# A change to a kernel

A Trainium2 kernel in Tile. Each change is traced through the code before it is run; then its result is given, and at the end why.

## The inputs

From the reference program:

~~~python
D_MODEL = 1024
BATCH = 1
SEQ = 2048
DEPTH = 1
DEC_BATCH = 1
DEC_SEQ = 256
PAST_LEN = 128
MIX_WIDTH = D_MODEL
MLA_HEADS = 8
QK_NOPE_DIM = 64
QK_ROPE_DIM = 32
V_HEAD_DIM = 64
Q_LORA_RANK = 256
KV_LORA_RANK = 128
KV_A_DIM = KV_LORA_RANK + QK_ROPE_DIM
QK_HEAD_DIM = QK_NOPE_DIM + QK_ROPE_DIM
MLA_WIDTH = MLA_HEADS * V_HEAD_DIM
ROPE_THETA = 10000.0
Q_BLOCK = 128
SSD_HEADS = 8
SSD_HEAD_DIM = 64
SSD_WIDTH = SSD_HEADS * SSD_HEAD_DIM
SSD_GROUPS = 2
HEADS_PER_GROUP = SSD_HEADS // SSD_GROUPS
D_STATE = 128
D_CONV = 5
CHUNK = 128
CONV_DIM = SSD_WIDTH + 2 * SSD_GROUPS * D_STATE
D_IN_PROJ = Q_LORA_RANK + KV_A_DIM + SSD_WIDTH + CONV_DIM + 2 * SSD_HEADS
IN_SPLITS = [Q_LORA_RANK,
             Q_LORA_RANK + KV_A_DIM,
             Q_LORA_RANK + KV_A_DIM + SSD_WIDTH,
             Q_LORA_RANK + KV_A_DIM + SSD_WIDTH + CONV_DIM]
D_FF = -(-8 * D_MODEL // (3 * 256)) * 256
EPS = 1e-6
kernel_name = 'hymba_mla_ssd_bidir_encoder'
~~~

## The kernel

This version passes the check below. Parts that the changes do not touch are left out, as marked.

~~~python
import math
from collections import deque
from contextlib import ExitStack
import numpy as np
import concourse.bass as bass
import concourse.tile as tile
from concourse import mybir
from concourse._compat import with_exitstack
F32 = mybir.dt.float32
F32R = mybir.dt.float32r
I32 = mybir.dt.int32
AF = mybir.ActivationFunctionType
# ... lines 13 to 15 left out
DRAM = bass.MemoryType.DRAM
P = 128
D = 1024
KD = D // P
NH = 8
NOPE, ROPE, VD = 64, 32, 64
QKD = NOPE + ROPE
QL, KVL = 256, 128
SH, SP, NG, NST = 8, 64, 2, 128
SW = SH * SP
# ... lines 26 to 28 left out
NF = FF // P
# ... lines 30 to 35 left out
def hymba_kernel(ctx: ExitStack, tc: tile.TileContext, io, seqs, dbg=None):
    nc = tc.nc
    T = sum(x.shape[0] for x, _ in seqs)
    NT = T // P
    tile_src, tile_dst, tile_pos, seq_tiles = [], [], [], []
    for x, y in seqs:
        first = len(tile_src)
        n = x.shape[0] // P
        seq_tiles.append((first, n))
        for i in range(n):
            tile_src.append(x[i * P:(i + 1) * P, :])
            tile_dst.append(y[i * P:(i + 1) * P, :])
            tile_pos.append(i)
    def blocks(size):
        out = []
        for first, n in seq_tiles:
            for i in range(0, n, size):
                out.append((first + i, min(size, n - i)))
# ... lines 54 to 56 left out
    base = ctx.enter_context(tc.tile_pool(name="base", bufs=1))
    mixer = ExitStack()
    const = mixer.enter_context(tc.tile_pool(name="const", bufs=1))
    dram = ctx.enter_context(tc.tile_pool(name="dram", bufs=1, space=DRAM))
    later = []
    def cload(name, shape, src, pool=const, now=False):
        t = pool.tile(shape, F32, name=name)
        later.append(lambda: nc.sync.dma_start(t, src))
        if now:
            later.pop()()
        return t
    ident = cload("ident", [P, P], io["c_mats"][:, 0, :], base, True)
    g_attn = cload("g_attn", [P, KD], io["attn_norm_g"], now=True)
    cm = cload("cm", [P, 5, P], io["c_mats"][:, 1:, :])
    m_le, m_gt, m_ge, m_lt, m_one = (cm[:, i, :] for i in range(5))
    g_ffn = cload("g_ffn", [P, KD], io["ffn_norm_g"], base)
    g_q = cload("g_q", [P, 2], io["q_a_norm_g"])
    g_kv = cload("g_kv", [P, 1], io["kv_a_norm_g"])
    cw = cload("cw", [P, KD, NTAP], io["conv_w"])
    cb = cload("cb", [P, KD], io["conv_b"])
    rows = cload("rows", [P, 40], io["c_rows"].to_broadcast([P, 40]))
    dtb, alog, dskip = rows[:, 0:16], rows[:, 16:32], rows[:, 32:40]
    dtall = const.tile([P, NT, 16], F32, name="dtall")
# ... lines 80 to 86 stand in the diff
    d_off = dram.tile([4, 2 * NT, SH, P], F32, name="d_off")
    d_x2 = [dram.tile([P, D], F32, name=f"d_x2{i}") for i in range(NT)]
    def f(t):
        return t.bitcast(F32)
    def pool(stack, name, bufs, **kw):
        return stack.enter_context(tc.tile_pool(name=name, bufs=bufs, reuse_waits="tile", **kw))
    def mm3(ps, wh, wl, xh, xl, start, stop):
        nc.tensor.matmul(ps, wh, xh, start=start, stop=False)
        nc.tensor.matmul(ps, wh, xl, start=False, stop=False)
        nc.tensor.matmul(ps, wl, xh, start=False, stop=stop)
    def split_w(hi, lo, raw, eng="pool"):
        if eng == "pool":
            nc.gpsimd.tensor_scalar(hi, raw, 1.0, 0.0, op0=ALU.mult, op1=ALU.add)
        elif eng == "act":
            nc.scalar.activation(hi, raw, AF.Copy)
        else:
            nc.vector.tensor_copy(hi, raw)
        nc.vector.tensor_tensor(lo, raw, f(hi), op=ALU.subtract)
    def split_ps(hi, lo, ps, g=None):
        if g is None:
            nc.scalar.activation(hi, ps, AF.Copy)
            nc.vector.tensor_tensor(lo, ps, f(hi), op=ALU.subtract)
        else:
            nc.scalar.activation(hi, ps, AF.Copy, scale=g)
            nc.vector.scalar_tensor_tensor(lo, ps, g, f(hi), op0=ALU.mult, op1=ALU.subtract)
    def rsqrt(pool, ss, n, width, name):
        ms = pool.tile([P, n], F32, name="rs_ms", tag="rs_ms")
        y = pool.tile([P, n], F32, name="rs_y", tag="rs_y")
        u = pool.tile([P, n], F32, name="rs_u", tag="rs_u")
        nc.vector.tensor_scalar(ms, ss, 1.0 / width, EPS, op0=ALU.mult, op1=ALU.add)
        nc.vector.tensor_scalar(y.bitcast(I32), ms.bitcast(I32), -0.5, MAGIC, op0=ALU.mult, op1=ALU.add)
        for _ in range(3):
            nc.vector.scalar_tensor_tensor(u, y, -0.5, y, op0=ALU.mult, op1=ALU.mult)
            nc.vector.tensor_tensor(u, u, ms, op=ALU.mult)
            nc.vector.scalar_tensor_tensor(y, u, 1.5, y, op0=ALU.add, op1=ALU.mult)
        return y
    banks = pool(ctx, "banks", 1, space=PSUM)
    cycles = {"m": ["ma", "mb"], "t": ["ta", "ta", "tb"]}
    def bank(tag):
        if tag in cycles:
            cycles[tag].append(cycles[tag].pop(0))
            tag = cycles[tag][-1]
        return banks.tile([P, 512], F32, name=f"bank_{tag}", tag=tag, bufs={"ma": 2, "mb": 2, "ta": 2, "tb": 1, "o": 1}[tag])
    hpool = ExitStack()
    hp = pool(hpool, "h", 2, side="right")
    with ExitStack() as ph:
# ... lines 133 to 135 left out
        sb = pool(ph, "a_sb", 2)
# ... lines 137 to 141 left out
        def load_w(dst_hi, dst_lo, src, n):
            raw = sb.tile([P, 2, 512], F32, name="raw", tag="kq", bufs=5)
# ... lines 144 to 146 left out
        def x_rows(t0, nt, room=None):
            ss = sb.tile([P, nt], F32, name="ss", tag="ss")
# ... lines 149 to 168 left out
        def rope(src, nh, pos, name):
# ... lines 170 to 176 left out
            nc.gpsimd.tensor_tensor(a, v, cosb, op=ALU.mult)
            nc.gpsimd.tensor_tensor(b, v, sinb, op=ALU.mult)
            nc.gpsimd.tensor_tensor(v[:, :, 0, :], a[:, :, 0, :], b[:, :, 1, :], op=ALU.subtract)
            nc.gpsimd.tensor_tensor(v[:, :, 1, :], a[:, :, 1, :], b[:, :, 0, :], op=ALU.add)
        def latent(t0, i, hT, ssl):
            hT, c = hT[i // 2], slice(i % 2 * P, (i % 2 + 1) * P)
            ps = bank("m")
            for k in range(KD):
                mm3(ps[:, :WA], hT[:, 0, k, c], hT[:, 1, k, c], wa[:, 0, k, :], wa[:, 1, k, :], k == 0, k == KD - 1)
            lat = sb.tile([P, WA], F32, name="lat", tag="lat", bufs=4)
            nc.scalar.activation(lat, ps[:, :WA], AF.Copy)
            junk2 = sb.tile([P, QL], F32, name="junk2", tag="junk2", bufs=1)
            nc.scalar.activation(junk2, lat[:, :QL], AF.Square, accum_out=ssl[:, 0, i:i + 1])
            nc.scalar.activation(junk2[:, :KVL], lat[:, QL:QL + KVL], AF.Square, accum_out=ssl[:, 1, i:i + 1])
            nc.vector.tensor_copy(dtall[:, t0 + i, :], lat[:, QL + KVL + ROPE:])
            rope(lat[:, QL + KVL:QL + KVL + ROPE].rearrange("p (h r) -> p h r", h=1), 1, tile_pos[t0 + i], "k")
            return lat
        def gate(t0, i, hT):
            hT, c = hT[i // 2], slice(i % 2 * P, (i % 2 + 1) * P)
            ps = bank("m")
            for k in range(KD):
                mm3(ps, hT[:, 0, k, c], hT[:, 1, k, c], wz[:, 0, k, :], wz[:, 1, k, :], k == 0, k == KD - 1)
            z = sb.tile([P, SW], F32, name="z", tag="z")
            nc.scalar.activation(z, ps, AF.Silu)
            nc.sync.dma_start(d_z[t0 + i], z)
        def latent_turn(t0, nt, lats, ssl):
            n = nt * P
            rq = rsqrt(sb, ssl[:, 0, :], nt, QL, "q")
            rk = rsqrt(sb, ssl[:, 1, :], nt, KVL, "k")
            for i in range(nt):
                nc.vector.tensor_scalar(lats[i][:, :QL], lats[i][:, :QL], rq[:, i:i + 1], None, op0=ALU.mult)
                nc.vector.tensor_scalar(lats[i][:, QL:QL + KVL], lats[i][:, QL:QL + KVL], rk[:, i:i + 1], None, op0=ALU.mult)
            lT = sb.tile([P, 2, 3, 512], F32R, name="lT", tag="lT", bufs=1)
            for j in (2, 0, 1):
                ps = bank("t")
                for i in range(nt):
                    nc.tensor.transpose(ps[:, i * P:(i + 1) * P], lats[i][:, j * P:(j + 1) * P], ident)
                split_ps(lT[:, 0, j, :n], lT[:, 1, j, :n], ps[:, :n], g_q[:, j:j + 1] if j < 2 else g_kv[:, 0:1])
            ps = bank("t")
            for i in range(nt):
# ... lines 217 to 223 stand in the diff
            ps = bank("m")
            c = slice(p * P, (p + 1) * P)
            mm3(ps[:, :n], wk[:, 0, 0, c], wk[:, 1, 0, c], lT[:, 0, 2, :n], lT[:, 1, 2, :n], True, True)
            ks = sb.tile([P, 2, 512], F32R, name="kq", tag="kq", bufs=5)
            split_ps(ks[:, 0, :n], ks[:, 1, :n], ps[:, :n])
            nc.sync.dma_start(d_k[p][:, :, t0 * P:t0 * P + n], f(ks)[:, :, :n])
        def vals(t0, i, lT):
            c = slice(i * P, (i + 1) * P)
            ps = bank("m")
            mm3(ps, lT[:, 0, 2, c], lT[:, 1, 2, c], wk[:, 0, 1, :], wk[:, 1, 1, :], True, True)
# ... lines 234 to 237 left out
        def queries(t0, i, lT, qs):
            c = slice(i * P, (i + 1) * P)
            q = sb.tile([P, NH, QKD], F32, name="q", tag="q", bufs=4)
            for j in range(2):
                ps = bank("m")
                s = slice(j * 384, (j + 1) * 384)
                for k in range(2):
                    mm3(ps[:, :384], lT[:, 0, k, c], lT[:, 1, k, c], wq[:, 0, k, s], wq[:, 1, k, s], k == 0, k == 1)
                nc.scalar.activation(q[:, j * 4:(j + 1) * 4, :], ps[:, :384].rearrange("p (h d) -> p h d", h=4), AF.Copy, scale=SCALE)
            rope(q[:, :, NOPE:], NH, tile_pos[t0 + i], "q")
            qs[i] = q
        def query_turn(t0, nt, qs, h):
            n = nt * P
            ps = bank("t")
            for i in range(nt):
                nc.tensor.transpose(ps[:QKD, i * P:(i + 1) * P], qs[i][:, h, :], ident)
            qst = sb.tile([P, 2, 512], F32R, name="kq", tag="kq", bufs=5)[:QKD]
            split_ps(qst[:, 0, :n], qst[:, 1, :n], ps[:QKD, :n])
            nc.sync.dma_start(d_q[h][:, :, t0 * P:t0 * P + n], f(qst)[:, :, :n])
        def load_pair(w, src, n, k):
            load_w(w[:, 0, k:k + 2, :], w[:, 1, k:k + 2, :], src[:, k:k + 2, :], n)
        def load_rest():
            for k in range(0, KD, 2):
                load_pair(wz, io["w_z"], SW, k)
            load_w(wk[:, 0], wk[:, 1], io["w_kv"], 512)
            for j in range(2):
                s = slice(j * 384, (j + 1) * 384)
                load_w(wq[:, 0, :, s], wq[:, 1, :, s], io["w_q"][:, :, s], 384)
        bl = blocks(4)[::-1]
        with tc.manual_schedule(engines={mybir.EngineType.DVE}):
            room = sb.tile([P, 3, D], F32, name="room", tag="lT", bufs=1) if bl[0][1] < 4 else None
            xs, hT = x_rows(*bl[0], room), new_hT(bl[0][1])
            for k in range(0, KD, 2):
                load_pair(wa, io["w_a"], WA, k)
                x_turn(xs, bl[0][1], hT, k)
                x_turn(xs, bl[0][1], hT, k + 1)
        load_rest()
        for job in later:
            job()
        todo = deque()
        for b, (t0, nt) in enumerate(bl):
# ... lines 279 to 284 stand in the diff
            for i in range(nt):
                lats.append(latent(t0, i, hT, ssl))
                for _ in range(4 if i else 0):
                    if todo:
                        todo.popleft()()
            while todo:
                todo.popleft()()
            if nxt:
                for j, t in enumerate(hT):
                    nc.sync.dma_start(d_hT[t0 + 2 * j], f(t))
                xs = x_rows(*nxt)
            gates = deque(lambda i=i: gate(t0, i, hT) for i in range(nt))
            for i in range(nt // 2 if b else nt):
                gates.popleft()()
            lT = latent_turn(t0, nt, lats, ssl)
            qs = {}
            work = [lambda i=i: queries(t0, i, lT, qs) for i in range(nt)]
            work += [lambda p=p: keys(t0, nt, lT, p) for p in range(NH // 2)]
            work += [lambda i=i: vals(t0, i, lT) for i in range(nt)]
            if nxt:
                while gates:
                    gates.popleft()()
                hT = new_hT(nxt[1])
                turns = [lambda k=k: x_turn(xs, nxt[1], hT, k) for k in range(KD)]
            else:
                turns = []
                work[nt + 2:nt + 2] = gates
            for i, job in enumerate(work):
                job()
                if i < len(turns):
                    turns[i]()
            for job in turns[len(work):]:
                job()
            todo.extend(lambda h=h, t0=t0, nt=nt, qs=qs: query_turn(t0, nt, qs, h) for h in range(NH))
        while todo:
            todo.popleft()()
    dpool = pool(mixer, "decays", 1)
    dfs, dtd, dec, dts, coarse, fine, off = (dpool.tile([P, 2, NT, SH], F32, name=m) for m in ("dfs", "dtd", "dec", "dts", "coarse", "fine", "off"))
    dsplit = dpool.tile([P, 2, NT, SH], F32, name="dsplit")
    av = dpool.tile([P, 16], F32, name="av")
    with ExitStack() as ph:
        st = pool(ph, "b_st", 2)
        wps = [pool(ph, f"b_w{i}", 1) for i in range(3)]
        wx = [wps[(j + 4) // 5].tile([P, 2, KD, P], F32R, name=f"wx{j}") for j in range(KD)]
        def soften():
# ... lines 330 to 332 left out
            nc.vector.tensor_scalar(av, av, -1.0, None, op0=ALU.mult)
            u, e, s, s2, w = (t.rearrange("p d c h -> p (d c h)").rearrange("p (c h) -> p c h", h=16) for t in (dfs, dtd, dec, coarse, fine))
            nc.vector.tensor_tensor(u, dtall, bc(dtb), op=ALU.add)
            nc.vector.tensor_scalar(e, u, -1.0, None, op0=ALU.mult)
            nc.vector.tensor_tensor(e, e, u, op=ALU.min)
            nc.scalar.activation(e, e, AF.Exp)
            nc.vector.tensor_scalar(s, e, 2.0, None, op0=ALU.add)
            nc.vector.reciprocal(s, s)
            nc.vector.tensor_tensor(s, s, e, op=ALU.mult)
            nc.vector.tensor_tensor(s2, s, s, op=ALU.mult)
            nc.vector.tensor_scalar(w, s2, 2.0 / 17, None, op0=ALU.mult)
            for c in (15, 13, 11, 9, 7, 5, 3):
                nc.vector.scalar_tensor_tensor(w, w, 2.0 / c, s2, op0=ALU.add, op1=ALU.mult)
            nc.vector.scalar_tensor_tensor(w, w, 2.0, s, op0=ALU.add, op1=ALU.mult)
            nc.vector.scalar_tensor_tensor(u, u, 0.0, w, op0=ALU.max, op1=ALU.add)
            da = e
            nc.vector.tensor_tensor(da, u, bc(av), op=ALU.mult)
            for d in range(2):
                nc.vector.tensor_copy(dts[:, d], u[:, :, d * SH:(d + 1) * SH])
                nc.vector.tensor_copy(dsplit[:, d], da[:, :, d * SH:(d + 1) * SH])
            nc.vector.tensor_scalar(coarse, dsplit, GRID, None, op0=ALU.add)
            nc.vector.tensor_scalar(coarse, coarse, -GRID, None, op0=ALU.add)
            nc.vector.tensor_tensor(fine, dsplit, coarse, op=ALU.subtract)
# ... lines 356 to 361 stand in the diff
        bl = blocks(BT)
        n = BT * P
        starts = {a for a, _ in seq_tiles}
        X, Y, H = {}, {}, {}
        def load_h(b):
            t0, nt = bl[b]
            H[b] = hp.tile([P, 2, KD, n], F32R, name="hT", tag="hT")
            nc.sync.dma_start(f(H[b]), d_hT[t0])
        H.update(enumerate(hT))
        for j in range(KD):
            raw = st.tile([P, KD, P], F32, name="rawx", tag="rawx")
            nc.sync.dma_start(raw, io["w_x"][:, j])
            c = slice(j * P, (j + 1) * P)
# ... lines 375 to 381 stand in the diff
                for k in range(KD):
                    mm3(ps[:, jj, :], wx[j + jj][:, 0, k, :], wx[j + jj][:, 1, k, :], H[b][:, 0, k, :], H[b][:, 1, k, :], k == 0, k == KD - 1)
            nc.scalar.activation(X[b][:, j:j + 2, 2:n + 2], ps, AF.Copy)
        def last(b):
            return b + 1 == len(bl) or bl[b + 1][0] in starts
        def halo(b, j):
            c = slice(j, j + 2)
            if bl[b][0] in starts:
                nc.gpsimd.memset(X[b][:, c, 0:2], 0.0)
            else:
                nc.scalar.activation(X[b][:, c, 0:2], X[b - 1][:, c, n:n + 2], AF.Copy)
                nc.scalar.activation(X[b - 1][:, c, n + 2:n + 4], X[b][:, c, 2:4], AF.Copy)
            if last(b):
                nc.gpsimd.memset(X[b][:, c, n + 2:n + 4], 0.0)
        def conv(b, j):
            t0, nt = bl[b]
            if j == 0:
                Y[b] = sb.tile([P, KD, n], F32, name="Y", tag="Y")
            x, y = X[b], Y[b]
            for j in (j, j + 1):
                nc.scalar.activation(y[:, j, :], x[:, j, 0:n], AF.Identity, bias=cb[:, j:j + 1], scale=cw[:, j, 0:1])
                for t in range(1, NTAP):
                    nc.vector.scalar_tensor_tensor(y[:, j, :], x[:, j, t:t + n], cw[:, j, t:t + 1], y[:, j, :], op0=ALU.mult, op1=ALU.add)
            if j == KD - 1:
# ... lines 406 to 415 left out
        for d, m in enumerate((m_gt, m_lt)):
            nc.vector.tensor_scalar(never[:, d], m, -2.0 ** 100, None, op0=ALU.mult)
        for d in range(2):
            r = mp.tile([P, SH, P], F32R, name=f"rows{d}")
            o = mp.tile([P, P], F32R, name=f"offs{d}")
            raw = sb.tile([P, SH + 1, P], F32, name="rk", tag="Y")
# ... lines 422 to 425 left out
        def load_rows(c):
            for d in range(2):
                r, o = fix[d]
                for q in range(3):
                    at = (0, 8, 32)[q]
                    nc.sync.dma_start(f(r)[at:at + SH], d_cum[q, d * NT + c, :SH * SH * P].rearrange("(h x l) -> h x l", h=SH, l=P))
                for q in range(4):
                    at = (16, 24, 40, 48)[q]
# ... lines 434 to 490 left out
        def scan(c, y, w, xs, bt, yo, xd):
# ... lines 492 to 496 left out
            old = state["s"]
            if old is not None:
                po = bank("tb")
# ... lines 500 to 502 left out
                to = mp.tile([P, SH, SP], F32, name="to", tag="to")
                nc.vector.tensor_tensor(to, po.rearrange("p (h d) -> p h d", h=SH), hb(dfs, 0, c), op=ALU.mult)
                nc.gpsimd.tensor_tensor(yo, yo, to, op=ALU.add)
            for d in range(2):
                po = bank("tb")
# ... lines 508 to 510 left out
                ns = sb.tile([P, SW], F32, name=f"ns{d}", tag=f"ns{d}")
# ... lines 512 to 541 left out
        for b in range(nb + 2):
            parts = {}
            if 0 <= b - 2 < nb:
                t0, nt = bl[b - 2]
                ys = [Y[b - 2][:, :, i * P:(i + 1) * P] for i in range(nt)]
            else:
                nt, ys = 0, []
# ... lines 549 to 574 left out
    mla = {}
    for t0, nt in blocks(4):
        t = mpool.tile([P, nt, SW], F32, name=f"mla{t0}")
        mla.update({t0 + i: t[:, i:i + 1, :] for i in range(nt)})
        mla[t0, nt] = t
    HF = NF // 2
    d_B = {m: dram.tile([P, HF, 512], F32, name=f"d_B{m}") for m in (4, 5, 6, 7)}
    def block_sums():
        for j in range(HF):
            top, low = (op.tile([P, D], F32, name="o", tag="o") for _ in range(2))
            nc.sync.dma_start(top, io["w_down"][j])
            nc.sync.dma_start(low, io["w_down"][j + HF])
            yield
            b11, b12, b21, b22 = top[:, :512], top[:, 512:], low[:, :512], low[:, 512:]
            for m, out, x, y in ((5, b11, b12, b11), (7, b12, b22, b12), (6, b22, b22, b11), (4, b21, b21, b22)):
                nc.gpsimd.tensor_tensor(out, x, y, op=ALU.subtract)
                yield
                nc.sync.dma_start(d_B[m][:, j], out)
    G = 3
    W = G * P
    assert NT % (2 * G) == 0
    order = [c for c, _ in falling(1)]
    parts = [(order[i:i + G], order[i + G:i + 2 * G]) for i in range(0, NT, 2 * G)]
    kv0 = pool(mixer, "c_kv0", 1)
    small = pool(mixer, "d_s", 2)
    w0p = pool(mixer, "d_w0", 1)
    ends = {a + m - 1 for a, m in seq_tiles}
    bst, wo, mix = {}, {}, {}
    def load_wo(k, home):
        wo[k] = home.tile([P, 2, D], F32R, name=f"wo{k}")
        raw = op.tile([P, D], F32, name="o", tag="o")
        nc.sync.dma_start(raw, io["w_out"][:, k, :])
        split_w(wo[k][:, 0], wo[k][:, 1], raw, "pool" if k % 2 else "act")
    def mix_tiles():
        a = kv0.tile([P, 9, SW], F32, name="mixk", tag="k")
        b = kv0.tile([P, NT * P], F32, name="mixv", tag="v")
        mix["y"], mix["z"], mix["sc"] = ([a[:, i, :] for i in r] for r in ((0, 1, 2), (3, 4), (5, 6)))
        mix["g"] = a[:, 7], a[:, 8]
        mix["nsb"], mix["to"] = ([b[:, i * SW:(i + 1) * SW] for i in r] for r in ((0, 1), (2,)))
        mix["ct"] = [b[:, 3 * SW + i * NG * P:3 * SW + (i + 1) * NG * P] for i in range(2)]
        nc.sync.dma_start(mix["g"][0], io["mix_g"][:, :SW].to_broadcast([P, SW]))
        nc.sync.dma_start(mix["g"][1], io["mix_g"][:, SW:].to_broadcast([P, SW]))
    def nxt(name):
        mix[name].append(mix[name].pop(0))
        return mix[name][-1]
    def hbd(a, c):
# ... lines 621 to 666 stand in the diff
                held.append(turn.popleft()())
                if not hold:
                    release()
            while len(prod) > LAG or (prod and not more):
                prod.popleft()()
                if not more:
# ... lines 673 to 685 stand in the diff
            nc.sync.dma_start(f(v), d_v[:, h, :].rearrange("(t p) d -> p t d", p=P))
            return k, v
        def block(h, k, v, t0, nt, s0, sn):
            n = nt * P
# ... lines 690 to 704 stand in the diff
                mm3(ps[:, :m * P], q[:, 0, c], q[:, 1, c], k[:, 0, kk], k[:, 1, kk], True, True)
                nc.vector.tensor_reduce(mx[:, j:j + 1], ps[:, :m * P], axis=AX.X, op=ALU.max, negate=nch == 1)
                return ps
# ... lines 708 to 720 stand in the diff
                    if j == min(1, nch - 1):
                        release()
                        while tail:
                            tail.popleft()()
                    if 2 <= j < nch - 1 or j == 2 == nch - 1:
                        step()
                if nch == 1:
                    step()
                    weight(i, 0, pss[0], mx[:, 0:1])
                    step()
                    continue
                nc.vector.tensor_reduce(mx[:, nch:nch + 1], mx[:, :nch], axis=AX.X, op=ALU.max, negate=True)
                bias = mx[:, nch:nch + 1]
                for j in range(nch - 1):
                    if j < 2:
                        step()
                    weight(i, j, pss[j], bias)
                tail.append(lambda i=i, ps=pss[-1], bias=bias: weight(i, nch - 1, ps, bias))
                step(hold=True)
            po = [None]
            def turned(kt):
# ... lines 742 to 747 stand in the diff
            def product(kt, pT):
                if kt == 0:
                    po[0] = bank("o")
                nc.tensor.matmul(po[0][:, :n], v[:, s0 + kt, :], pT[:, 0, :n], start=kt == 0, stop=False)
                nc.tensor.matmul(po[0][:, :n], v[:, s0 + kt, :], pT[:, 1, :n], start=False, stop=kt == sn - 1)
                if kt == sn - 1:
                    finish()
            def finish():
                ot = lp.tile([P, 512], F32, name="ot", tag="ot")
                nc.scalar.activation(ot[:, :n], po[0][:, :n], AF.Copy)
                late.append((count[0] + 2, lambda: turned_back(ot)))
            def turned_back(ot):
                ri = sb.tile([P, 4, 1], F32, name="ri", tag="ri")
                if nch > 1:
                    nc.vector.tensor_reduce(ri[:, :nt], rs[:, :nt], axis=AX.X, op=ALU.add)
                    nc.vector.reciprocal(ri[:, :nt], ri[:, :nt])
                else:
                    nc.vector.reciprocal(ri[:, :nt], rs[:, :nt])
                ps = bank("t").rearrange("p (i t d) -> p i t d", i=4, t=2)
                for i in range(nt):
                    nc.tensor.transpose(ps[:, i], ot[:, i * P:(i + 1) * P], ident)
                lo = sb.tile([P, 4, VD], F32, name="lo", tag="lo", bufs=1)
                nc.scalar.activation(lo[:, :nt], ps[:, :nt, 1, :], AF.Copy)
                nc.vector.tensor_tensor(lo[:, :nt], ps[:, :nt, 0, :], lo[:, :nt], op=ALU.add)
                nc.gpsimd.tensor_tensor(mla[t0, nt][:, :, h * VD:(h + 1) * VD], lo[:, :nt], ri[:, :nt].to_broadcast([P, nt, VD]), op=ALU.mult)
            for kt in range(sn):
                turn.append(lambda kt=kt: turned(kt))
        work = [(h, s0 + o, min(4, sn - o), s0, sn) for h in range(NH) for s0, sn in seq_tiles for o in list(range(0, sn, 4))[::-1 if h == NH - 1 else 1]]
        heads = {}
        def next_block():
            h, *rest = work.pop(0)
            if h not in heads:
                heads[h] = load_head(h)
            block(h, *heads[h], *rest)
# ... lines 782 to 803 stand in the diff
                step()
    hbs = [pool(ctx, "e_hb0", 1, side="right")]
    H, first_xs = {}, {}
    def columns_of(s, half, xs):
        h = hbs[half].tile([P, KD, W], F32, name=f"hB{half}", tag="hB")
        for k in range(KD):
            ps = bank(("tb", "o")[k % 2])
            for i in range(G):
                nc.tensor.transpose(ps[:, i * P:(i + 1) * P], xs[i][:, k * P:(k + 1) * P], ident)
            nc.scalar.activation(h[:, k, :], ps[:, :W], AF.Copy, scale=g_ffn[:, k:k + 1])
# ... lines 814 to 820 stand in the diff
            for part, src in enumerate((mla[c][:, 0, :], y)):
                ps = bank("t").rearrange("p (k n) -> p k n", k=4)
                for k in range(4):
                    nc.tensor.transpose(ps[:, k, :], src[:, k * P:(k + 1) * P], ident)
                split_ps(mT[:, 0, part * 4:part * 4 + 4, :], mT[:, 1, part * 4:part * 4 + 4, :], ps)
            return mT
        def project(c, mT):
            xt = mp.tile([P, D], F32, name="xr", tag="xr")
            nc.sync.dma_start(xt, tile_src[c])
            for half in range(2):
                s = slice(half * 512, (half + 1) * 512)
                ps = bank("m")
                for k in range(KD):
                    mm3(ps, mT[:, 0, k, :], mT[:, 1, k, :], wo[k][:, 0, s], wo[k][:, 1, s], k == 0, k == KD - 1)
                nc.vector.tensor_tensor(xt[:, s], ps, xt[:, s], op=ALU.add)
            nc.sync.dma_start(d_x2[c], xt)
            if c in order[:2 * G]:
                xn = op.tile([P, D], F32, name="o", tag="o")
                ss = sb.tile([P, 1], F32, name="ss5", tag="ss5")
                nc.scalar.activation(xn, xt, AF.Square, accum_out=ss)
                r = rsqrt(sb, ss, 1, D, "g")
                nc.vector.tensor_scalar(xn, xt, r, None, op0=ALU.mult)
                first_xs[c] = xn
            if c == order[G]:
# ... lines 845 to 851 stand in the diff
            if 0 <= i - 2 < NT:
                mTs[i - 2] = turned(order[i - 2], ys.pop(i - 2))
            if 0 <= i - 3 < NT:
                project(order[i - 3], mTs.pop(i - 3))
    mixer.close()
    HK = KD // 2
    hbs.append(pool(ctx, "e_hb1", 1, side="right"))
    MS = (1, 2, 6, 5, 3, 7, 4)
    d_A = {(m, s): dram.tile([P, HF, G, P], F32, name=f"d_A{m}_{s}") for m in MS for s in range(len(parts))}
    with ExitStack() as ph:
        rp = pool(ph, "e_raw", 3)
        u1 = pool(ph, "e_u1", 1)
        wp = pool(ph, "e_w", 8)
        up = pool(ph, "e_u", 1)
        tp = pool(ph, "e_t", 2)
        gp = pool(ph, "e_g", 1)
        sb = pool(ph, "e_sb", 2)
        def normed(tiles):
            xs = []
            for c in tiles:
                if c in first_xs:
                    xs.append(first_xs.pop(c))
                    continue
                xt = op.tile([P, D], F32, name="o", tag="o")
                nc.sync.dma_start(xt, d_x2[c])
                ss = sb.tile([P, 3], F32, name="ss3", tag="ss3")
                for half in range(2):
                    junk = tp.tile([P, 512], F32, name="junk4", tag="S1")
                    nc.scalar.activation(junk, xt[:, half * 512:(half + 1) * 512], AF.Square, accum_out=ss[:, half:half + 1])
                nc.vector.tensor_tensor(ss[:, 2:3], ss[:, 0:1], ss[:, 1:2], op=ALU.add)
                r = rsqrt(sb, ss[:, 2:3], 1, D, "f")
                nc.vector.tensor_scalar(xt, xt, r[:, 0:1], None, op0=ALU.mult)
                xs.append(xt)
# ... lines 885 to 887 left out
        def split(dst, src):
            nc.scalar.activation(dst[:, 0], src, AF.Copy)
            nc.vector.tensor_tensor(dst[:, 1], src, f(dst)[:, 0], op=ALU.subtract)
# ... lines 891 to 915 left out
        def weights(s, j, m, u):
            if m == 1:
                raw = rp.tile([P, 2, KD, P], F32, name="rawf", tag="rawf")
                nc.sync.dma_start(raw, io["w_gu"][u, :, j::HF])
                raws[u] = raw, None
            raw, s1 = raws[u]
# ... lines 922 to 950 left out
        X, Z, V, C = {}, {}, {}, {}
        def new(name, bufs=1):
            return gp.tile([P, W], F32, name=name, tag=name, bufs=bufs)
        def taken(name, u, ps):
# ... lines 955 to 1013 left out
        for i, (s, j, m, u) in enumerate(groups):
# ... lines 1015 to 1017 left out
            if s + 1 < len(parts) and u:
                if m == 1 and j in (4, 7):
                    turned(s + 1, (j - 4) // 3)
                if j == HF - 1 and m in (1, 2, 5, 3, 7, 4):
# ... lines 1022 to 1024 left out
    with ExitStack() as ph:
        rp = pool(ph, "f_raw", 4)
        ap = pool(ph, "f_a", 2)
        pool(ph, "f_pad", 1).tile([P, 16], F32, name="pad")
        wp = pool(ph, "f_w", 16)
        cp = pool(ph, "f_c", 1)
        gp = pool(ph, "f_g", 1)
        sb = pool(ph, "f_sb", 2)
        gf = gp.tile([P, D], F32, name="gf")
        nc.sync.dma_start(gf, io["final_norm_g"].to_broadcast([P, D]))
        acc = {}
        B = {1: (0, 0), 2: (1, 0), 3: (1, 1)}
        def columns(m, j):
            raw = rp.tile([P, 512], F32, name="rawd", tag="rawd")
            if m in B:
                i, half = B[m]
                nc.sync.dma_start(raw, io["w_down"][j + i * HF, :, half * 512:(half + 1) * 512])
            else:
                nc.sync.dma_start(raw, d_B[m][:, j])
            w = wp.tile([P, 2, 512], F32R, name="wd", tag="wd")
            nc.scalar.activation(w[:, 0], raw, AF.Copy)
            nc.vector.tensor_tensor(w[:, 1], raw, f(w)[:, 0], op=ALU.subtract)
            return w
        n_a = [0]
        def operand(m, s, t):
# ... lines 1050 to 1059 stand in the diff
            nc.scalar.activation(junk, y, AF.Square, accum_out=sst)
            r = rsqrt(sb, sst, 1, D, "o")
            nc.vector.scalar_tensor_tensor(y, y, r, gf, op0=ALU.mult, op1=ALU.mult)
            nc.sync.dma_start(tile_dst[c], y)
        def add(out, ps, x):
            nc.vector.tensor_tensor(out, ps, x, op=ALU.add)
        L, R = slice(0, 512), slice(512, 1024)
        AHEAD = 5
        work = [(m, s, t) for m in (1, 6, 5, 7, 3, 4, 2) for s in range(len(parts)) for t in range(G)]
        n_m = len(parts) * G
        cols = {m: [] for m, _, _ in work}
        def prepare(m, upto):
# ... lines 1072 to 1089 stand in the diff
            y0, y1 = acc[lo[t]], acc[hi[t]]
            if m == 1:
                nc.scalar.activation(y0[:, L], ps, AF.Copy)
            elif m == 6:
                add(y1[:, L], ps, y0[:, L])
            elif m == 5:
                add(y0[:, R], ps, y1[:, L])
            elif m == 7:
                add(y1[:, R], ps, y0[:, R])
                add(y1[:, L], ps, y1[:, L])
            elif m == 3:
                add(y0[:, R], ps, y0[:, R])
                for c in (hi[t], lo[t]):
                    xt = op.tile([P, D], F32, name="o", tag="o")
                    nc.sync.dma_start(xt, d_x2[c])
                    nc.vector.tensor_tensor(acc[c], acc[c], xt, op=ALU.add)
            elif m == 4:
                add(y1[:, L], ps, y1[:, L])
                finish(hi[t], y1)
            else:
                add(y0[:, L], ps, y0[:, L])
                finish(lo[t], y0)
def layout(inputs):
# ... lines 1113 to 1119 left out
    cuts = np.cumsum([0, QL, KVL + ROPE, SW, CONVD, 2 * SH])
    out["w_a"] = kp(np.concatenate([w[:, :cuts[2]], w[:, cuts[4]:]], axis=1))
    out["w_z"] = kp(w[:, cuts[2]:cuts[3]])
    out["w_x"] = kp(w[:, cuts[3]:cuts[4]]).reshape(P, KD, KD, P).transpose(0, 2, 1, 3)
# ... lines 1124 to 1126 left out
    out["w_out"] = kp(a["w_out"][0])
    gu = np.stack([a["w_gate"][0], a["w_up"][0]])
    out["w_gu"] = gu.reshape(2, KD, P, NF, P).transpose(0, 2, 3, 1, 4)
    out["w_down"] = a["w_down"][0].reshape(NF, P, D)
    def cols(g):
# ... lines 1132 to 1148 left out
    for q, at in enumerate((16, 24, 40, 48)):
# ... lines 1150 to 1168 left out
~~~

## The check

Each version is built for the chip and then run in the instruction-level simulator with its race detector on. The run must end, and the outputs must be finite and agree with the reference within bounds. A version can fail by a data race, a semaphore race, a deadlock, NaN or inf, wrong values, a read of memory that it has not written, or a refusal by the build. The simulator fills memory that was never written with NaN and refuses most reads of bytes that still belong to an earlier tile. Tile gives a tile its slot at its first write; tiles of one tag take their slots in the order in which the code first writes them, while other ready work may be reordered; a deadlock over slots is found when the kernel is built.

## Change 1, to the kernel above

~~~diff
--- before.py
+++ after.py
@@ -80,7 +80,7 @@
     d_hT = {t0: dram.tile([P, 2, KD, nt * P], F32, name=f"d_hT{t0}") for t0, nt in blocks(2)}
     d_q = [dram.tile([QKD, 2, T], F32, name=f"d_q{h}") for h in range(NH)]
     d_k = [dram.tile([P, 2, T], F32, name=f"d_k{p}") for p in range(NH // 2)]
-    d_kr = dram.tile([ROPE, 2, T], F32, name="d_kr")
+    d_kr = dram.tile([2 * ROPE, 2, T], F32, name="d_kr")
     d_v = dram.tile([T, NH, P], F32, name="d_v")
     d_z, d_y, d_C, d_sb = ([dram.tile([P, SW if m != "C" else NG * P], F32, name=f"d_{m}{i}") for i in range(NT)] for m in ("z", "y", "C", "sb"))
     d_cum = dram.tile([3, 2 * NT, SH * (SH + 1) * P], F32, name="d_cum")
@@ -217,7 +217,7 @@
                 nc.tensor.transpose(ps[:ROPE, i * P:(i + 1) * P], lats[i][:, QL + KVL:QL + KVL + ROPE], ident)
             krs = sb.tile([P, 2, 512], F32R, name="kq", tag="kq", bufs=5)[:ROPE]
             split_ps(krs[:, 0, :n], krs[:, 1, :n], ps[:ROPE, :n])
-            nc.sync.dma_start(d_kr[:, :, t0 * P:t0 * P + n], f(krs)[:, :, :n])
+            nc.sync.dma_start(d_kr[:ROPE, :, t0 * P:t0 * P + n], f(krs)[:, :, :n])
             return lT
         def keys(t0, nt, lT, p):
             n = nt * P
@@ -279,6 +279,7 @@
             n = nt * P
             if b == 2:
                 nc.sync.dma_start(d_cum.rearrange("q g x -> (q g) x"), io["c_zero"])
+                nc.sync.dma_start(d_kr[ROPE:].rearrange("r t n -> r (t n)"), io["c_zero"][:ROPE, :2 * T])
             nxt = bl[b + 1] if b + 1 < len(bl) else None
             ssl = sb.tile([P, 2, nt], F32, name="ssl", tag="ssl")
             lats = []
@@ -356,6 +357,7 @@
             nc.vector.tensor_scalar(off, dts, 1e-37, None, op0=ALU.max)
             nc.scalar.activation(off, off, AF.Ln)
         soften()
+        xp = pool(ph, "b_x", 3)
         mp = pool(ph, "b_m", 1)
         sb = pool(ph, "b_sb", 2)
         BT = 2
@@ -375,7 +377,7 @@
             split_w(wx[j][:, 0], wx[j][:, 1], raw, "pool" if j % 2 else "act")
         def proj(b, j):
             if j == 0:
-                X[b] = sb.tile([P, KD, n + 4], F32, name="X", tag="X", bufs=3)
+                X[b] = xp.tile([P, KD, n + 4], F32, name="X", tag="X")
             ps = bank("ma").rearrange("p (j n) -> p j n", j=2)
             for jj in range(2):
                 c = slice((j + jj) * P, (j + jj + 1) * P)
@@ -621,46 +623,72 @@
         return a[:, 1, c, :].rearrange("p (h o) -> p h o", o=1).to_broadcast([P, SH, SP])
     def by_head(a):
         return a.rearrange("p (h d) -> p h d", h=SH)
-    def ssd_out(c):
+    def ssd_loads(c):
         y, z, sc = nxt("y"), nxt("z"), nxt("sc")
         nc.sync.dma_start(y, d_y[c])
         nc.sync.dma_start(z, d_z[c])
         nc.sync.dma_start(sc, d_sb[c])
+        ct = None
         if c not in ends:
             ct = nxt("ct")
             nc.sync.dma_start(ct, d_C[c])
-            old = bst["s"]
-            ns = nxt("nsb")
-            nc.gpsimd.tensor_tensor(by_head(ns), by_head(old), hbd(dec, c), op=ALU.mult)
-            nc.vector.tensor_tensor(ns, ns, sc, op=ALU.add)
-            bst["s"] = ns
-            po = bank("t")
+        return y, z, sc, ct
+    def ssd_steps(c, y, z, sc, ct, done):
+        hold = {}
+        def scanned():
+            hold["old"], hold["ns"] = bst["s"], nxt("nsb")
+            nc.gpsimd.tensor_tensor(by_head(hold["ns"]), by_head(hold["old"]), hbd(dec, c), op=ALU.mult)
+            hold["po"] = bank("t")
             for g in range(NG):
                 s = slice(g * 256, (g + 1) * 256)
-                nc.tensor.matmul(po[:, s], ct[:, g * P:(g + 1) * P], old[:, s], start=True, stop=True)
-            to = nxt("to")
-            nc.vector.tensor_tensor(by_head(to), by_head(po), hbd(dfs, c), op=ALU.mult)
-            nc.gpsimd.tensor_tensor(y, y, to, op=ALU.add)
-        else:
-            bst["s"] = sc
-        nc.vector.tensor_tensor(y, y, z, op=ALU.mult)
-        ss = small.tile([P, 16], F32, name="ss2", tag="ss2")
-        nc.scalar.activation(z, y, AF.Square, accum_out=ss[:, 1:2])
-        return y, z, ss
+                nc.tensor.matmul(hold["po"][:, s], ct[:, g * P:(g + 1) * P], hold["old"][:, s], start=True, stop=True)
+        def added():
+            hold["to"] = nxt("to")
+            nc.vector.tensor_tensor(by_head(hold["to"]), by_head(hold["po"]), hbd(dfs, c), op=ALU.mult)
+            nc.vector.tensor_tensor(hold["ns"], hold["ns"], sc, op=ALU.add)
+            bst["s"] = hold["ns"]
+        def summed():
+            nc.gpsimd.tensor_tensor(y, y, hold["to"], op=ALU.add)
+        def gated():
+            if c in ends:
+                bst["s"] = sc
+            nc.vector.tensor_tensor(y, y, z, op=ALU.mult)
+        def squared():
+            ss = small.tile([P, 16], F32, name="ss2", tag="ss2", bufs=3)
+            nc.scalar.activation(z, y, AF.Square, accum_out=ss[:, 1:2])
+            done(y, z, ss)
+        return ([] if c in ends else [scanned, added, summed]) + [gated, squared]
+    def ssd_out(c):
+        out = []
+        for job in ssd_steps(c, *ssd_loads(c), lambda *a: out.extend(a)):
+            job()
+        return out
+    def gather_steps(c, y, z, ss):
+        hold = {}
+        def squared():
+            nc.scalar.activation(z, mla[c][:, 0, :], AF.Square, accum_out=ss[:, 0:1])
+        def rooted():
+            hold["r"] = rsqrt(small, ss[:, :2], 2, SW, "m")
+        def mixed():
+            nc.vector.scalar_tensor_tensor(mla[c][:, 0, :], mla[c][:, 0, :], hold["r"][:, 0:1], mix["g"][0], op0=ALU.mult, op1=ALU.mult)
+        def scaled():
+            nc.vector.scalar_tensor_tensor(y, y, hold["r"][:, 1:2], mix["g"][1], op0=ALU.mult, op1=ALU.mult)
+        return [squared, rooted, mixed, scaled]
     def gather(c, y, z, ss):
-        nc.scalar.activation(z, mla[c][:, 0, :], AF.Square, accum_out=ss[:, 0:1])
-        r = rsqrt(small, ss[:, :2], 2, SW, "m")
-        nc.vector.scalar_tensor_tensor(mla[c][:, 0, :], mla[c][:, 0, :], r[:, 0:1], mix["g"][0], op0=ALU.mult, op1=ALU.mult)
-        nc.vector.scalar_tensor_tensor(y, y, r[:, 1:2], mix["g"][1], op0=ALU.mult, op1=ALU.mult)
+        for job in gather_steps(c, y, z, ss):
+            job()
         return y
     with ExitStack() as ph:
         kvs = [kv0]
         qp = pool(ph, "c_q", 2)
+        pr0, pr1 = pool(ph, "c_p0", 1), pool(ph, "c_p1", 1)
+        free = deque((pr0 if i < 12 else pr1, f"pr{i}") for i in range(20))
         lp = pool(ph, "c_l", 2)
         sb = pool(ph, "c_sb", 2)
         kvs.append(pool(ph, "c_kv1", 1))
         turn, prod, late, held, tail, count = deque(), deque(), deque(), deque(), deque(), [0]
         LAG = 4
+        jobs = deque()
         def step(hold=False):
             more = bool(turn)
             if turn:
@@ -673,13 +701,15 @@
                     break
             if late and late[0][0] <= count[0]:
                 late.popleft()[1]()
+            if jobs and count[0] % 2:
+                jobs.popleft()()
             count[0] += 1
         def release():
             while held:
                 held.popleft()()
         def load_head(h):
             kv = kvs[h % 2]
-            k = kv.tile([QKD, 2, T], F32R, name="k", tag="k")
+            k = kv.tile([P, 2, T], F32R, name="k", tag="k")
             nc.sync.dma_start(f(k)[:NOPE], d_k[h // 2][(h % 2) * NOPE:(h % 2 + 1) * NOPE])
             nc.sync.dma_start(f(k)[NOPE:], d_kr)
             v = kv.tile([P, NT, P], F32R, name="v", tag="v")
@@ -690,15 +720,16 @@
             first = count[0] == 0
             chunks = [(a, min(4, sn - a)) for a in range(0, sn, 4)]
             nch = len(chunks)
-            q = qp.tile([QKD, 2, 512], F32R, name="q", tag="q")
-            nc.sync.dma_start(f(q)[:, :, :n], d_q[h][:, :, t0 * P:t0 * P + n])
-            rs = sb.tile([P, 4, nch], F32, name="rs", tag="rs", bufs=4)
-            pr = {}
+            q = qp.tile([P, 2, 512], F32R, name="q", tag="q")
+            nc.sync.dma_start(f(q)[:QKD, :, :n], d_q[h][:, :, t0 * P:t0 * P + n])
+            nc.sync.dma_start(f(q)[QKD:, :, :n], d_q[h][:P - QKD, :, t0 * P:t0 * P + n])
+            rs = qp.tile([P, 4, 4], F32, name="rs", tag="rs", bufs=4)[:, :, :nch]
+            pr, taken = {}, {}
             def score(i, j, mx):
                 a, m = chunks[j]
                 c = slice(i * P, (i + 1) * P)
-                if first and i % 2 and j < 3:
-                    ps = bank("t")
+                if first and i < 3:
+                    ps = bank(("ma", "ma", "ta", "ta")[j])
                 else:
                     ps = bank("m")
                 kk = slice((s0 + a) * P, (s0 + a + m) * P)
@@ -708,13 +739,15 @@
             def weight(i, j, ps, bias):
                 m = chunks[j][1]
                 if sn > 2:
-                    e = sb.tile([P, 512], F32, name="pr", tag="pr", bufs=20)
+                    at = free.popleft()
+                    e = at[0].tile([P, 512], F32, name="pr", tag=at[1])
+                    taken.setdefault(j, []).append(at)
                 else:
                     e = sb.tile([P, 256], F32, name="pr1", tag="pr1", bufs=2)
                 nc.scalar.activation(e[:, :m * P], ps[:, :m * P], AF.Exp, bias=bias, accum_out=rs[:, i, j:j + 1])
                 pr[i, j] = e
             for i in range(nt):
-                mx = sb.tile([P, 5], F32, name="mx", tag="mx", bufs=4)
+                mx = qp.tile([P, 16], F32, name="mx", tag="mx", bufs=4)
                 pss = []
                 for j in range(nch):
                     pss.append(score(i, j, mx))
@@ -742,6 +775,8 @@
                 ps = bank("t")
                 for i in range(nt):
                     nc.tensor.transpose(ps[:, i * P:(i + 1) * P], pr[i, kt // 4][:, kt % 4 * P:(kt % 4 + 1) * P], ident)
+                if kt % 4 == 3:
+                    free.extend(taken.pop(kt // 4, ()))
                 pT = lp.tile([P, 2, 512], F32R, name="pT", tag="pT", bufs=6)
                 prod.append(lambda: product(kt, pT))
                 return lambda: split_ps(pT[:, 0, :n], pT[:, 1, :n], ps[:, :n])
@@ -782,22 +817,37 @@
         next_block()
         sums = block_sums()
         with tc.manual_schedule(engines={mybir.EngineType.PE, mybir.EngineType.Activation, mybir.EngineType.DVE, mybir.EngineType.Pool}):
-            ys = {}
+            ys, third = {}, []
             while work:
                 next_block()
                 for _ in range(2):
                     next(sums, None)
-                if len(work) == 3:
+                if len(work) == 4:
                     for _ in sums:
                         pass
                     mix_tiles()
-                    load_wo(0, w0p)
-                if len(work) < 3:
-                    ys[2 - len(work)] = ssd_out(order[2 - len(work)])
-                if len(work) == 1:
-                    ys[0] = gather(order[0], *ys[0])
-            for i in (1, 2):
-                ys[i] = gather(order[i], *ys[i])
+                    wo[0] = w0p.tile([P, 2, D], F32R, name="wo0")
+                    raw = op.tile([P, D], F32, name="o", tag="o")
+                    nc.sync.dma_start(raw, io["w_out"][:, 0, :])
+                    jobs.extend([
+                        lambda: nc.scalar.activation(wo[0][:, 0], raw, AF.Copy),
+                        lambda: nc.vector.tensor_tensor(wo[0][:, 1], raw, f(wo[0])[:, 0], op=ALU.subtract)])
+                    loads = [ssd_loads(c) for c in order[:2]]
+                    for i in range(2):
+                        jobs.extend(ssd_steps(order[i], *loads[i], lambda *a, i=i: ys.update({i: a})))
+                    jobs.append(lambda: third.append(ssd_loads(order[2])))
+                if len(work) == 3:
+                    while jobs:
+                        jobs.popleft()()
+                    jobs.extend(ssd_steps(order[2], *third[0], lambda *a: ys.update({2: a})))
+                if len(work) == 2:
+                    while jobs:
+                        jobs.popleft()()
+                    jobs.extend(job for t in zip(*(gather_steps(order[i], *ys[i]) for i in range(3))) for job in t)
+            while jobs:
+                jobs.popleft()()
+            for i in range(3):
+                ys[i] = ys[i][0]
             while tail:
                 tail.popleft()()
             while turn or prod or late:
@@ -814,7 +864,7 @@
         H[s, half] = h
     with ExitStack() as ph:
         sb = pool(ph, "d_sb", 2)
-        wp = pool(ph, "d_w", 1)
+        wps = [pool(ph, f"d_w{k}", 1) for k in range(1, KD)]
         mp = pool(ph, "d_m", 2)
         def turned(c, y):
             mT = mp.tile([P, 2, KD, P], F32R, name="mT", tag="mT", bufs=3)
@@ -845,7 +895,7 @@
                 columns_of(0, 0, [first_xs.pop(t) for t in order[:G]])
         mTs = {}
         for k in range(1, KD):
-            load_wo(k, wp)
+            load_wo(k, wps[k - 1])
         for i in range(2, NT + 3):
             if 2 < i < NT:
                 ys[i] = gather(order[i], *ssd_out(order[i]))
@@ -1050,10 +1100,19 @@
             raw = ap.tile([P, HF, P], F32, name="rawa", tag="rawa")
             nc.sync.dma_start(raw, d_A[m, s][:, :, t])
             n_a[0] += 1
+            if n_a[0] == 3:
+                out = []
+                for j in range(0, HF, 4):
+                    jn = min(4, HF - j)
+                    a = op.tile([P, 2, 4, P], F32R, name="a3", tag="o")
+                    nc.scalar.activation(a[:, 0, :jn], raw[:, j:j + jn], AF.Copy)
+                    nc.vector.tensor_tensor(a[:, 1, :jn], raw[:, j:j + jn], f(a)[:, 0, :jn], op=ALU.subtract)
+                    out += [(a[:, 0, i, :], a[:, 1, i, :]) for i in range(jn)]
+                return out
             a = hbs[n_a[0] % 2].tile([P, 2, HF, P], F32R, name="as", tag="hB")
             nc.scalar.activation(a[:, 0], raw, AF.Copy)
             nc.vector.tensor_tensor(a[:, 1], raw, f(a)[:, 0], op=ALU.subtract)
-            return a
+            return [(a[:, 0, j, :], a[:, 1, j, :]) for j in range(HF)]
         def finish(c, y):
             junk = gp.tile([P, D], F32, name="junk5", tag="junk5")
             sst = sb.tile([P, 1], F32, name="sst", tag="sst")
@@ -1072,18 +1131,18 @@
             while len(cols[m]) < upto:
                 cols[m].append(columns(m, len(cols[m])))
         prepare(1, AHEAD)
-        ahead = operand(*work[0])
+        ahead = deque(operand(*w) for w in work[:3])
         for i, (m, s, t) in enumerate(work):
             lo, hi = parts[s]
             prepare(m, HF)
-            a = ahead
-            if i + 1 < len(work):
-                ahead = operand(*work[i + 1])
+            a = ahead.popleft()
+            if i + 1 < len(work) and not ahead:
+                ahead.append(operand(*work[i + 1]))
             if i % n_m == n_m - 2 and i + 2 < len(work):
                 prepare(work[i + 2][0], AHEAD)
             ps = bank("m")
             for j in range(HF):
-                mm3(ps, a[:, 0, j, :], a[:, 1, j, :], cols[m][j][:, 0], cols[m][j][:, 1], j == 0, j == HF - 1)
+                mm3(ps, *a[j], cols[m][j][:, 0], cols[m][j][:, 1], j == 0, j == HF - 1)
             if m == 1:
                 for c in (lo[t], hi[t]):
                     acc[c] = cp.tile([P, D], F32, name=f"acc{c}", tag=f"acc{c}")
~~~

### Trace

1. The diff, in order.
- `d_kr` grows to 64 rows. `latent_turn` writes rows 0..31, and at `b == 2` a DMA from `c_zero` fills rows 32..63.
- `X` moves from `sb` to a new pool `xp`, 3 slots.
- `ssd_out` becomes `ssd_loads` plus `ssd_steps`; `gather` becomes `gather_steps`; `ss2` gets `bufs=3`.
- The 20 `pr` slots become 20 tags `pr0..pr19` in two pools, handed out by the deque `free`. `step` pops one of `jobs` on odd counts.
- `k` and `q` get 128 partitions; `rs` and `mx` move to `qp`.
- First-block scores use tags `ma`/`ta` directly.
- The mixing work is spread over the last blocks through `jobs`, starting at `len(work) == 4`.
- `d_w` is split into seven pools.
- `operand` returns a list; its third call uses `op` tiles, and three operands are fetched ahead.

2. Padding of k and q. T is not printed. `NT % 6 == 0`, together with SEQ 2048 and DEC_SEQ 256, suggests 16 + 2 tiles, so NT = 18 and T = 2304. `f(k)[NOPE:]` covers partitions 64..127, matching 64 rows of `d_kr`. Rows 32..63 come from `c_zero[:32, :4608]`. `c_zero` fills the view of `d_cum`, [108, 9216], so the slice lies inside it. `blocks(4)` gives 5 blocks, so `b == 2` occurs. q rows 96..127 read `d_q[h][:32]`, which `query_turn` writes for every tile. The extra products are finite times zero. Closed.

3. `pr` slots: can `free.popleft()` meet an empty deque? The first block has i = 0..3 and four chunks: 15 weights, plus one left in `tail`, so 5 are free at its end. In the next block, at j = 1 of i = 0, `tail` pops one (4 left). Each i takes one step at j = 2, two in the weight loop and one with hold, so four. For i = 0, kt = 0, 1, 2 are turned while three weights pop (1 left). Then kt = 3 runs `free.extend(taken.pop(0))`, giving 5. The same cycle repeats for i = 1, 2, 3. The two-tile block has 4 steps and takes no slot from `free`, so the reserve only grows there. Every reuse comes after the four transposes that read the old tile, so PE does not wait on its own later work. Closed by `if kt % 4 == 3`.

4. First-block banks. For i < 3 the scores take ma, ma, ta, ta. The fourth bank of i = 0 is read by the tail weight at j = 1 of i = 1, before the second `ta` at j = 3 of i = 1 is written. No turn runs in that block. Closed.

5. `mix_tiles` at `len(work) == 4`. The block just traced is the first of head 7, in kv1. Are readers of head 6 in kv0 still to come? Head 6's long block left 16 turns. The two-tile block takes 4 of them and adds 2, leaving 14. Head 7's first block has 16 steps: 14 turns with LAG 4 leave 4 products, and the two idle steps pop one each. Two products of head 6, reading its `v`, are still untraced.

6. They are traced at steps 3 and 4 of head 7's second block, when `prod` exceeds 4. `mixv` is first written by the `ct` DMA of `order[1]`, which must wait for them. In those four steps at most two jobs run, and the first two are the `wo[0]` halves, which touch no kv0. The first job that needs `ct` comes later. PE and the others therefore see the products before anything that needs `mixv`. The DMA queue is not among the manual engines, so the next block's q load may go ahead of the waiting `ct` load. No cycle is shown, only a delay.

7. Rotations in `mix`. `order[0]` takes y0, z0, sc0; `order[1]` takes y1, z1, sc1, ct0; `order[2]` takes y2, z0, sc0, ct1. If `order[0]` is an end, the state is sc0. It is read by `scanned` and replaced in `added`, both before the queued `third.append(ssd_loads(order[2]))`. z0 is only scratch after its `squared`. `ss2` has three tiles live at once and `bufs=3`. Closed for these.

8. The gather jobs, queued at `len(work) == 2`:
`jobs.extend(job for t in zip(*(gather_steps(order[i], *ys[i]) for i in range(3))) for job in t)`.
The `zip` yields squared 0, 1, 2, then rooted 0, 1, 2, then mixed 0, 1, 2, then scaled 0, 1, 2. Does everything made by `rooted` have three slots?

9. `rooted` runs `hold["r"] = rsqrt(small, ss[:, :2], 2, SW, "m")`. `rsqrt` returns `y = pool.tile([P, n], F32, name="rs_y", tag="rs_y")`, with no `bufs` of its own. The pool is `small = pool(mixer, "d_s", 2)`. The tag `rs_y` thus has two slots, while `ss2` was given three.
- rooted 0 writes `rs_y` in slot 0, rooted 1 in slot 1.
- rooted 2 first writes its `y` with the `MAGIC` `tensor_scalar` on DVE and needs slot 0.
- Slot 0 is released only after its last readers: mixed 0 (`hold["r"][:, 0:1]`) and scaled 0 (`hold["r"][:, 1:2]`), both `nc.vector.scalar_tensor_tensor`.

`rs_ms` and `rs_u` are dead after each call, so only `rs_y` is short.

10. Could DVE run mixed 0 and scaled 0 first? Every job runs inside `with tc.manual_schedule(engines={... DVE ...})`, including the final `while jobs` drain. DVE is therefore held to the order of the code, in which rooted 2 precedes mixed 0. The Trainium skill's overview has each engine run its own instruction stream, and its PSUM page has the VectorE queue strictly first-in first-out. The slot's release waits on instructions behind the one that wants the slot, on the same engine. That is a cycle on every schedule, independent of timing.

11. In the old code, `gather` ran its mixed and scaled operations straight after each `rsqrt`, so one `rs_y` was live at a time. The new single-tile `gather(c, ...)` also runs its jobs in sequence and is fine. Only the interleaved three are affected.

12. Remaining places. `X` keeps three slots under the same tag. `load_wo(k, wps[k - 1])` covers k = 1..7 with seven pools. `operand` call 3 writes the `a3` tiles: HF is FF/P/2 = 11 with D_FF 2816, so jn = 4, 4, 3, and each piece of 2 × 4 × 128 fp32 equals the 4 KiB of an `o` tile. Three `o` tiles stay live until work item 3; the slot count of `op` is left out, so this stays open. `ahead` starts with three and refills only when empty, so `popleft` always finds one. The space totals cannot be formed from the printed lines.

13. Weighing. The padding, the `pr` deque and the early `mix_tiles` hold as far as printed. The three-wide interleave needs three live `rs_y` tiles from two slots, with DVE in fixed order, so rooted 2 waits for scaled 0, which stands behind it. Neither a race nor wrong values can follow, because Tile waits for the slot rather than overwriting it. The forecast is a slot deadlock found at build.

Verdict before the run: it deadlocks (chance of passing: 4 in 100).

### Result

The version deadlocked.

~~~text
DeadlockException: Deadlock detected!
Tile o_17692 (needed by I-17693, InstDMACopy from kernel.py::608) is waiting for a slot of tag 'o' (without tag= or offset=, a tile's tag is its name) of pool 'e_o' (bufs=4); all of that tag's slots are held by o_17672, o_17677, o_17682, o_17687.
Tile rs_y_17296 (needed by I-17299, InstTensorScalarPtr from kernel.py::117) is waiting for a slot of tag 'rs_y' (without tag= or offset=, a tile's tag is its name) of pool 'd_s' (bufs=2); all of that tag's slots are held by rs_y_17198, rs_y_17258.
Tile bank_tb_17358 (needed by I-17359, InstMatmult from kernel.py::777) is waiting for a slot of tag 'tb' of pool 'banks' (bufs=1); all of that tag's slots are held by bank_tb_17287.
If the tiles on a line above must be live at the same time, raise bufs= for their tag or give some of them another tag.
  line 1225, in kernel: nc = build(arrays)
  line 1219, in build: with tile.TileContext(nc, schedule_with_timeline_sim=True) as tc:
~~~

## Trying a fix

Steps 8 to 10 found this fault: `rs_y_17296` is the third `rooted`'s `y`, refused a third slot of `d_s` (bufs=2) while `rs_y_17198` and `rs_y_17258` await their `mixed` and `scaled`. A repair must put `scaled` 0 ahead of `rooted` 2; reordering needs no space.

~~~diff
--- before.py
+++ after.py
@@ -844,5 +844,6 @@
                     while jobs:
                         jobs.popleft()()
-                    jobs.extend(job for t in zip(*(gather_steps(order[i], *ys[i]) for i in range(3))) for job in t)
+                    jobs.extend(job for t in zip(*(gather_steps(order[i], *ys[i]) for i in range(2))) for job in t)
+                    jobs.extend(gather_steps(order[2], *ys[2]))
             while jobs:
                 jobs.popleft()()
~~~

Two tiles stay interleaved and the third follows, so at most two `rs_y` tiles are live, and `rooted` 2 finds the slot that `scaled` 0, now ahead of it on DVE, has released. The waits for `o` and `tb` likely stand behind that one. Twelve jobs remain and no pool changes size, so space is as before. The risk is a second fault after this point, such as the `a3` tiles in `op`, whose message pool has four slots for three of them. Chance of passing: 80 in 100.

The patched version passed the check.

The run confirms that this order of the twelve gather jobs builds and passes; the patched version was not run on a chip. It cures the fault and gives up part of the interleave: the third tile's four jobs now follow those of the other two. "A repair must put `scaled` 0 ahead of `rooted` 2" is too strong, since a third `rs_y` slot would also break this cycle. No other printed place needs the same mend.

## Why change 1 failed

The rule comes from the code and the message: a tile waits for a slot whose release lies behind it on the same engine, and `tc.manual_schedule` fixes the order there. Before the change `gather` ran root, mixed and scaled together, so one root was live at a time. The `tb` and `o` waits are likely consequences: for `tb`, the subtract that empties the bank also uses DVE.

On a chip. The build stops while the instructions are being ordered, so no program exists and nothing reaches a chip.

The trace in hindsight. One remark in step 3 is false, without effect on its conclusion: during the two-tile block `free` does give up a slot, because the last weight of the long block before it is popped from `tail` there and takes one (5 to 4) before kt = 3 returns four. Steps 8 to 10 decided it. The counts in steps 3 and 5 recompute: 15 weights leave 5 free, and 14 turns plus two idle steps leave two products.

Step 12 left the slot count of `op` open because its line is left out. The message gives `bufs=4` for `e_o`, which covers the three `a3` tiles, and the patched version passed with them unchanged. Step 2 inferred 18 tiles from constants and the assertion. The trace did not foresee the `tb` and `o` waits.

To carry over. When per-tile jobs that were run one tile at a time are interleaved across several tiles, count for every tag, including those inside helpers such as `rsqrt`, how many tiles are live at once, and compare with its `bufs` while the engine's order is fixed.
